# A change to a kernel

A Trainium2 kernel in raw Bass. Each change is traced through the code before it is run; then its result is given, and at the end why.

## The inputs

From the reference program:

~~~python
D_MODEL = 1024
BATCH = 1
SEQ = 256
DEPTH = 1
CHUNK = 64
Q_BLOCK = 128
EPS = 1e-6
FOX_HEADS = 4
FOX_DIM = 128
GDN_HEADS = 4
GDN_DK = 128
GDN_DV = 128
GDN_CONV = 4
SB_HEADS = 4
SB_DIM = 128
MEM_TOKENS = 256
MEM_HEADS = 4
MEM_DIM = 128
D_FF = 2816
FFN_CONV = 3
N_BRANCH = 3
FOX_W = FOX_HEADS * FOX_DIM
GDN_KW = GDN_HEADS * GDN_DK
GDN_VW = GDN_HEADS * GDN_DV
SB_W = SB_HEADS * SB_DIM
MEM_W = MEM_HEADS * MEM_DIM
IN_SPLITS = (
    FOX_W, FOX_W, FOX_W, FOX_HEADS,
    GDN_KW, GDN_KW, GDN_VW, GDN_HEADS, GDN_HEADS, GDN_VW,
    SB_W, SB_W, SB_W,
    N_BRANCH * D_MODEL,
)
N_IN = sum(IN_SPLITS)
RET_WIDTH = D_MODEL // 2
RET_HEADS = 4
RET_HEAD_DIM = RET_WIDTH // RET_HEADS
CONV_WIDTH = D_MODEL - RET_WIDTH
CONV_GROUPS = 8
CONV_K = 3
MIX_WIDTH = RET_WIDTH + CONV_WIDTH
IN_COLS = 4 * RET_WIDTH + 3 * CONV_WIDTH
CHUNK_2 = 128
ROPE_BASE = 10000.0
N_GROUPS = 8
EXPERTS_PER_GROUP = 8
N_EXPERTS = N_GROUPS * EXPERTS_PER_GROUP
TOP_K = 2
MOE_BLOCK = 128
def setup_inputs(seed=0):
    out = dict(first_inputs(seed))
    for name, value in second_inputs(seed + 1).items():
        if name != "x":
            out[name + "_2"] = value
    return out
def setup_inputs(seed=0):
    import zlib
    import numpy as np
    out = dict(_drawn_inputs(seed))
    spreads = {}
    factors = {'fox_qnorm': 5.192,
     'fox_knorm': 7.632,
     'gdn_onorm': 3.56,
     'gate_bias': 8.0,
     'norm_xq': 8.0,
     'norm_mem': 8.0,
     'mq_norm': 8.0,
     'mk_norm': 8.0,
     'ffn_conv_b': 4.565,
     'ret_gn_w_2': 5.577,
     'norm2_w_2': 3.207,
     'router_g_b_2': 8.0,
     'router_e_b_2': 8.0,
     'final_norm_w_2': 2.845}
    for name, (base, spread) in spreads.items():
        noise = np.random.default_rng([zlib.crc32(name.encode()), seed]).standard_normal(out[name].shape)
        drawn = base * np.exp(spread * noise) if base else spread * noise
        out[name] = __import__('jax').numpy.asarray(drawn.astype(out[name].dtype))
    for name, factor in factors.items():
        out[name] = (out[name] * factor).astype(out[name].dtype)
    return out
~~~

## The kernel

This version passes the check below. Parts that the changes do not touch are left out, as marked.

~~~python
from contextlib import ExitStack
import numpy as np
import concourse.bass as bass
from concourse import mybir
ALU = mybir.AluOpType
ACT = mybir.ActivationFunctionType
F32 = mybir.dt.float32
I32 = mybir.dt.int32
BF16 = mybir.dt.bfloat16
F32R = mybir.dt.float32r
AX = mybir.AxisListType.X
P = 128
T = 256
TT = T // P
D = 1024
DC = D // P
# ... lines 17 to 20 left out
E = 64
CAP = 32
GROUP = 4
NG = E // GROUP
MAXPASS = T // CAP
# ... lines 26 to 29 left out
SLOT = 4096
UNIT = 2048
RAW = 5
HIGH = 3
def columns(*parts):
    at, n = {}, 0
    for name, width in parts:
        at[name] = slice(n, n + width)
        n += width
    return at, n
C1, NC1 = columns(("ident", P), ("ones", 256), ("inv1024", P), ("eps", 1), ("before", P), ("slots", CAP),
                  ("outranks", E), ("steps", MAXPASS - 1),
                  ("inv128", P), ("tri", P), ("fox_mask", 384), ("sb_neg", 384), ("sb_mask", 384), ("chunk_mask", P),
                  ("levels", P * len(LEVELS)), ("sel", H * 256), ("negsel", H * P), ("reset", T))
C1_EARLY = C1["inv128"].start
C2, NC2 = columns(("rot", P), ("cosq", T), ("sinq", T), ("cosk", T), ("sink", T), ("decay", H * 384))
SM, NSM = columns(("norm_mix", DC), ("norm_xq", DC), ("norm_mem", DC), ("norm_ffn", DC), ("norm1", DC),
                  ("norm2", DC), ("final", DC), ("fox_q", 1), ("fox_k", 1), ("gdn_o", 1), ("mq", 1), ("mk", 1),
                  ("ret_gn", H), ("gate_b", 3 * DC), ("gdn_conv", 48), ("ffn_conv", 6 * FC), ("ffn_b", 2 * FC),
                  ("conv2", 12), ("rows", 3))
# ... lines 50 to 54 left out
for _j in range(FC // 2):
    UNITS += [f"U{_c}" for _c in (2 * _j + 2, 2 * _j + 3) if _c < FC] + [f"D{_j}"]
# ... lines 57 to 59 left out
ORDER = {name: n for n, name in enumerate(UNITS)}
def program(nc, c1_in, c2_in, sm_in, rb_in, x_in, mem_in, dense_in, rows_w_in, router_w_in, final_w_in, experts_in, out):
    with ExitStack() as ctx:
        sems = {}
        def sem(name):
            if name not in sems:
                sems[name] = ctx.enter_context(nc.semaphore(name))
            return sems[name]
        WORDS = 57128
        arena_at = -(-nc.sbuf_base // 32) * 32
# ... lines 70 to 76 stand in the diff
            assert at + int(np.prod(shape)) <= WORDS, (name, at, shape)
            t = nc.alloc_sbuf_tensor_at(name, [P, *shape], dtype, offset=arena_at + 4 * at)
            return t[(slice(None),) * (1 + len(shape))]
        def rounded(name, at, *shape):
            return placed(name, at, shape, F32R)
        def carve(stage, at, *parts):
            tensors = {}
            for name, *shape in parts:
                tensors[name] = placed(f"{stage}_{name}", at, shape)
                at += int(np.prod(shape))
            return tensors, at
        A, FREE = carve("a", 0, ("gdn_qk", H, 2, T), ("gdn_v", H, T), ("kd", 2 * H, 2, P), ("k_in", 2 * H, P),
                        ("k_tail", 2 * H, P), ("eg", H, T))
        RING = FREE
        raw = carve("w", RING, ("raw", RAW, UNIT))[0]["raw"]
        w_low = rounded("w_low", RING, RAW, UNIT)
# ... lines 93 to 101 stand in the diff
                      ("sb_q", H, T), ("sb_k", H, T), ("sb_v", TT, 512), ("gz", H, T), ("v_in", 2 * H, P),
                      ("state", H, P), ("s", 2, 384), ("pt", 2, 384), ("vnew", 512), ("rows", 6, T), ("tok", TT, 24), ("st", 32), ("rows_w", DC, ROWS_W))
        A.update(AB)
        A["tmp"] = carve("a", _ - DC * ROWS_W, ("tmp", 512))[0]["tmp"]
        A["h"] = carve("a", LATE, ("h", DC, T))[0]["h"]
# ... lines 107 to 112 left out
        CHUNK_ROWS = tuple(slice(c * CHUNK, (c + 1) * CHUNK) for c in range(2))
        A["gsb"] = half(sq[:, 4:8, :].rearrange("p a b -> p (a b)"), 512)
        A["tmp2"] = carve("a", LATE, ("tmp2", 4, 512))[0]["tmp2"]
        W4 = H * T
        ya = rounded("ya_high", LATE + 2 * W4, H, T), rounded("ya_low", LATE + 3 * W4, H, T)
        yc = rounded("yc_high", LATE + 5 * W4, H, T), rounded("yc_low", LATE + 6 * W4, H, T)
        yb = rounded("yb_high", LATE + 9 * W4, H, T), rounded("yb_low", LATE + 8 * W4, H, T)
        M_G = LATE + 4 * W4
        m_gained = rounded("m_gained_high", M_G, DC, T), rounded("m_gained_low", M_G + DC * T, DC, T)
        warm_zero = placed("warm_zero", M_G + 2 * DC * T, (P,), BF16)
        A["mixed"] = carve("a", 0, ("mixed", DC, T))[0]["mixed"]
        mixed = rounded("mixed_high", 3 * W4, DC, T), rounded("mixed_low", 5 * W4, DC, T)
        M, _ = carve("m", LATE, ("mem", DC, T), ("hm_hi", DC, T), ("hm_lo", DC, T), ("q", H, T), ("k", H, T), ("v", TT, 512),
                     ("s", 2, 512), ("pt", 2, 512), ("st", 32), ("sq", H, T), ("sq_q", H, T))
        mem_raw = placed("mem_raw", LATE + 2 * W4, (DC, T))
        mem_sq = placed("mem_sq", LATE + 5 * W4, (DC, T))
        hm = rounded("hm_high", LATE + 2 * W4, DC, T), rounded("hm_low", LATE + 4 * W4, DC, T)
        ym = rounded("ym_high", LATE + 6 * W4, H, T), rounded("ym_low", LATE + 7 * W4, H, T)
        F, _ = carve("f", LATE + DC * T, ("y", 3, 2, T), ("sa", 3, T), ("act", 2, T), ("act_hi", 4, T), ("act_lo", 4, T),
                     ("ym", 5, T), ("g_hi", DC, T), ("g_lo", DC, T), ("up", 2, 2, T))
        F_G = LATE + 8 * W4
        act_high, act_low = rounded("act_high", F_G - 13 * T, 4, T), rounded("act_low", F_G - 9 * T, 4, T)
        f_gained = rounded("f_gained_high", F_G, DC, T), rounded("f_gained_low", F_G + DC * T, DC, T)
        R, _ = carve("r", LATE, ("cat", DC, T), ("q", H, T), ("k", H, T), ("kraw", H, T), ("v", TT, 512), ("qraw", H, T),
                     ("g", H, T), ("gb", H, T), ("gc", H, T), ("pt", 2, 384))
        R_AT = {nm: LATE + DC * T + n * W4 for n, nm in enumerate(("q", "k", "kraw", "v", "qraw", "g", "gb", "gc", "pt"))}
        R["c2"] = carve("r", 0, ("c2", NC2))[0]["c2"]
        v_sums = carve("r", NC2, ("v_sums", 8))[0]["v_sums"]
        cat = rounded("cat_high", LATE + 2 * W4, DC, T), rounded("cat_low", LATE + 4 * W4, DC, T)
        R_G = LATE + DC * T + 6 * W4
        R_END = -(-_ // 8) * 8
        r_gained = rounded("r_gained_high", R_G, DC, T), rounded("r_gained_low", R_END, DC, T)
        X, X_END = carve("x", LATE, ("lg", TT, 72), ("one_g", TT, 8), ("el", TT, E), ("r", TT, 64),
                     ("gate", TT, E), ("member", TT, E), ("rank", TT, E), ("htok", TT, D), ("s", TT, GROUP * CAP),
                     ("sg", TT, GROUP * P), ("xt", DC, P), ("sil", P), ("act", P), ("actT", P), ("yb", T),
                     ("scat", T), ("count", 80))
        X["zero"] = placed("x_zero", X_END, (P,), BF16)
        X_END += P // 2
        X["router_w"] = carve("x", X_END + 3 * SLOT, ("router_w", DC, 72))[0]["router_w"]
        sq_last = half(X["htok"][:, 0, 0:2 * T])
        tok_w = carve("y", 0, ("w", D))[0]["w"]
        tok_sq = carve("y", H_AT + 2 * DC * T, ("sq", TT, 4, T))[0]["sq"]
        tok_out = carve("y", H_AT, ("out", TT, D))[0]["out"]
        tok_st = X["r"].rearrange("p a b -> p (a b)")
# ... lines 157 to 163 stand in the diff
        ident = C("ident")
        class Banks:
            def __init__(self, name, banks):
# ... lines 167 to 192 left out
                eng.sem_inc(sem(f"{self.name}_empty{self.units[unit] % len(self.banks)}"), 1)
            def emptied(self, ins, unit):
                ins.then_inc(sem(f"{self.name}_empty{self.units[unit] % len(self.banks)}"), 1)
        proj = Banks("proj", (0, 1, 2, 3))
        aux = Banks("aux", (4, 5, 6, 7))
        GU_BANK = (6, 4)
# ... lines 199 to 218 stand in the diff
        def loaded(name):
            n = place(name)
            return sem(f"unit_loaded{n}"), 16 * (1 + len([u for u in UNITS[:ORDER[name]] if place(u) == n]))
        WEIGHT_PIECES = {UNITS[0]: 4, UNITS[1]: 2}
# ... lines 223 to 243 left out
        block = ctx.enter_context(nc.Block())
        @block.tensor
        def _(pe):
# ... lines 247 to 254 left out
            def chunk_of(pair, *at):
                return [v[(slice(None), *at)] for v in pair]
# ... lines 257 to 326 left out
            def unit_in_pieces(name, steps):
                n, at = ORDER[name], DC // WEIGHT_PIECES[name]
                ps = half(proj.fill(pe, name))
                w = [v.rearrange("p (k n) -> p k n", k=DC) for v in (high(name), low(name))]
                for k in range(DC):
                    if k in steps:
                        steps[k]()
                    if k % at == 0:
                        pe.wait_ge(sem("w_low"), pieces(n) - WEIGHT_PIECES[name] + k // at + 1)
# ... lines 336 to 342 left out
            pe.wait_ge(sem("consts_loaded"), 16)
# ... lines 344 to 346 left out
            pe.wait_ge(sem("late_consts_loaded"), 48)
            ps = aux.fill(pe, "rows")
            for k in range(DC):
                last = mm(ps[0:ROWS_W, 0:T], A["rows_w"][:, k, :], A["h"][:, k, :], start=(k == 0), stop=(k == DC - 1))
            aux.filled(last, "rows")
# ... lines 352 to 358 left out
            pe.wait_ge(sem("late_consts_loaded"), 48)
            pe.wait_ge(sem("gdn_rows"), 1)
            for unit_name, rows_of in (("tok", ((0, 64), (1, 64))), ("tok_beta", ((2, 32),))):
                ps = aux.fill(pe, unit_name)
                for t in range(TT):
                    for j, (row, base) in enumerate(rows_of):
                        o = (len(rows_of) * t + j) * H
                        last = mm(ps[:, o:o + H], A["rows"][base:base + H, row, t * P:(t + 1) * P],
                                  ident[base:base + H, base:base + H], start=True, stop=True)
# ... lines 368 to 370 left out
            for t in range(TT):
                last = mm(ps[:, t * H:(t + 1) * H], A["rows"][0:H, 3, t * P:(t + 1) * P], ident[0:H, 0:H],
# ... lines 373 to 628 left out
            down_ps = [half(aux.fill(pe, f"down{b}")) for b in range(4)]
            def down(j):
                w = parts(f"D{j}", 2)
                ends = j == FC // 2 - 1
                steps = [(c, n) for c in range(2) for n in range(DC)]
                for c, n in sorted(steps, key=lambda step: step[1] // 2) if ends else steps:
# ... lines 635 to 639 left out
                    if ends and c == 1 and n % 2:
                        aux.filled(last, f"down{n // 2}")
                    elif not ends and n == DC - 1:
                        last.then_inc(sem("ffn_act_used"), 1)
                done[f"D{j}"] = aux.full("down3") if ends else (sem("ffn_act_used"), 2 * j + 2)
            up(2); up(3)
            up(4); down(0)
            up(5); down(1)
            for c in range(4, FC, 2):
# ... lines 649 to 651 left out
                down(c // 2)
# ... lines 653 to 770 left out
            ps = aux.fill(pe, "count")
            mm(ps[:, 0:E], C("ones", n=P), X["member"][:, 0, :], start=True, stop=False)
            aux.filled(mm(ps[:, 0:E], C("ones", n=P), X["member"][:, 1, :], start=False, stop=True), "count")
# ... lines 774 to 777 left out
                              X["s"][:, t, :], start=(t == 0), stop=(t == TT - 1))
                return last
# ... lines 780 to 798 stand in the diff
                                  expert_gu(j, k)[:, :, s * P:(s + 1) * P], start=(k == 0), stop=(k == DC - 1))
# ... lines 800 to 806 stand in the diff
                    gather_pair(1)
                    aux.wait_empty(pe, "rank")
                else:
                    for c in range(DC):
                        last = gather(c, 4 + c // 4, c % 4)
                        if c == 3:
                            last.then_inc(sem("xt_lo"), 1)
# ... lines 814 to 824 stand in the diff
                        last = nc.tensor.transpose(psum[:, 7, 256 + t * P:256 + (t + 1) * P],
                                                   X["sg"][:, t, j * P:(j + 1) * P], ident)
# ... lines 827 to 843 stand in the diff
                        for s in range(4):
# ... lines 845 to 854 stand in the diff
            last.then_inc(sem("moe_done"), 1)
        @block.scalar
        def _(act):
            chain = [0]
            ac = nc.scalar.activation
            def link(ins):
                chain[0] += 1
                ins.then_inc(sem("act_chain"), 1)
                act.wait_ge(sem("act_chain"), chain[0])
            warmed = [0]
            def warm(function):
                n = warmed[0]
                ac(warm_out[0:1, n:n + 1], c1[0:1, C1["eps"]], function)
# ... lines 868 to 878 left out
            def mean_root(name):
                act.wait_ge(*aux.full(f"ms_{name}"))
                ps = psum[:, aux.banks[aux.units[f"ms_{name}"] % len(aux.banks)], :]
                link(ac(sq[:, 0, :], ps[:, T:2 * T], ACT.Sqrt, scale=1.0 / (32 * D), bias=C("eps")))
# ... lines 883 to 908 left out
            act.dma_start(sm, sm_in).then_inc(sem("small_loaded"), 16)
# ... lines 910 to 913 left out
            def first_high(name, q):
                n = UNIT // WEIGHT_PIECES[name]
# ... lines 916 to 931 left out
            act.wait_ge(sem("consts_loaded"), 16)
# ... lines 933 to 938 left out
            for nm, first in (("gq", 0), ("gk", H), ("gv", 2 * H)):
                for u in range(2):
                    if nm == "gv":
                        ps = half(proj.wait(act, f"{nm}{u}"))
                    else:
                        ahead({"gq": "gv1", "gk": f"gz{u}"}[nm], 0)
                        act.wait_ge(sem("up_scaled"), first // 2 + u + 1)
                        ps = A[f"fox_{nm[1]}"][:, 2 * u:2 * u + 2, :]
                    for i in range(2):
                        ch = first + 2 * u + i
# ... lines 949 to 951 left out
            ps = aux.wait(act, "rows")
            rw = A["rows"]
            ac(rw[0:H, 4, :], ps[0:H, 0:T], ACT.Abs, bias=S_("rows", 0, 0, H))
            ac(rw[64:64 + H, 4, :], ps[64:64 + H, 0:T], ACT.Abs, bias=S_("rows", 2, 64, H))
            link(ac(rw[32:32 + H, 2, :], ps[32:32 + H, 0:T], ACT.Sigmoid))
            ac(rw[0:H, 4, :], rw[0:H, 4, :], ACT.Exp, scale=-1.0)
            ac(A["st"][64:64 + H, 30:31], S_("rows", 1, 64, H), ACT.Exp)
# ... lines 959 to 1036 left out
            def solve_evac(lv, c):
                ps = aux.wait(act, f"x{lv}{c}")
                rows = CHUNK_ROWS[c]
# ... lines 1040 to 1193 left out
            def tap(c):
                if c == 5 or c >= 6 and c % 2 == 0:
                    ahead(f"D{c // 2 - 2}")
# ... lines 1197 to 1217 left out
            ahead(f"D{FC // 2 - 2}")
# ... lines 1219 to 1221 left out
            ahead(f"D{FC // 2 - 1}")
# ... lines 1223 to 1301 left out
            ac(X["count"][:, 20:22], ps[:, 0:2], ACT.Sqrt, bias=C("eps")).then_inc(sem("n2_root"), 1)
            act.wait_ge(sem("n2_factor"), 1)
            def keep_htok(hf):
                for t in range(TT):
                    ps = proj.wait(act, f"htok{t}{hf}")
                    ac(X["htok"][:, t, hf * 512:(hf + 1) * 512], ps, ACT.Copy,
                       scale=X["count"][:, 22 + t:23 + t]).then_inc(sem("htok"), 1)
# ... lines 1309 to 1312 left out
            for t in range(TT):
                last = ac(X["r"][:, t, 8:16], X["lg"][:, t, 0:8], ACT.Exp, bias=X["r"][:, t, 1:2],
                          scale=X["count"][:, 22 + t:23 + t], accum_out=X["r"][:, t, 2:3])
            last.then_inc(sem("router_exp"), 1)
            act.wait_ge(sem("expert_max"), 1)
            for t in range(TT):
                last = ac(X["r"][:, t, 40:48], X["r"][:, t, 32:40], ACT.Exp, bias=X["r"][:, t, 4:5],
                          scale=X["count"][:, 22 + t:23 + t])
# ... lines 1321 to 1331 left out
            def group_pass(i, first=False):
                if not first:
                    act.wait_ge(sem("xt_lo"), i + 2)
                    ac(X["xt"][:, 0:4, :], half(psum[:, 4, :], P), ACT.Copy).then_inc(sem("xt_lo_kept"), 1)
                for j in range(GROUP):
                    q = i * GROUP + (j + 1)
                    act.wait_ge(sem("gate_up"), q + 3)
                    ac(X["sil"], psum[:, GU_BANK[j % 2], 0:P], ACT.Silu).then_inc(sem("e_silu"), 1)
                    act.wait_ge(sem("scatter"), q)
                    ac(X["scat"], psum[:, 7, 256:512], ACT.Copy).then_inc(sem("scatter_kept"), 1)
# ... lines 1342 to 1350 stand in the diff
            for t in range(TT):
                last = ac(tok_sq[:, t, :, :], psum[:, 0:4, t * T:(t + 1) * T], ACT.Square, accum_out=tok_st[:, t:t + 1])
            link(last)
            ac(tok_st[:, 2:4], tok_st[:, 0:2], ACT.Sqrt, scale=1.0 / D, bias=C("eps")).then_inc(sem("root_ready"), 1)
        @block.vector
        def _(dve):
            V = nc.vector
            chain = [0]
            def link(ins):
                chain[0] += 1
                ins.then_inc(sem("dve_chain"), 1)
                dve.wait_ge(sem("dve_chain"), chain[0])
# ... lines 1363 to 1414 left out
            def first_low(name, q):
                n = UNIT // WEIGHT_PIECES[name]
# ... lines 1417 to 1439 left out
            def conv(nm, u):
# ... lines 1441 to 1443 left out
                for s in (1, 2, 3):
                    for i in range(2):
                        ch = 2 * n + i
                        o = conv_dst(ch)[:, s:T]
                        ins = V.scalar_tensor_tensor(o, ps[:, i, 0:T - s], S_("gdn_conv", 4 * ch + 3 - s), o,
                                                     ALU.mult, ALU.add)
# ... lines 1450 to 1467 left out
            dve.wait_ge(sem("late_consts_loaded"), 48)
            ps = aux.wait(dve, "rows")
            dve.wait_ge(sem("rows_ln"), 1)
            rw = A["rows"]
            V.tensor_scalar(rw[0:H, 4, :], ps[0:H, 0:T], S_("rows", 0, 0, H), 0.0, ALU.add, ALU.min)
            link(V.tensor_scalar(rw[64:64 + H, 4, :], ps[64:64 + H, 0:T], S_("rows", 2, 64, H), 0.0, ALU.add, ALU.max))
            V.tensor_tensor(rw[0:H, 4, :], rw[0:H, 4, :], rw[0:H, 5, :], ALU.subtract)
            link(V.tensor_tensor(rw[64:64 + H, 4, :], rw[64:64 + H, 4, :], rw[64:64 + H, 5, :], ALU.add))
            aux.emptied(V.tensor_tensor_scan(rw[0:H, 3, :], C("ones", H), rw[0:H, 4, :], 0.0, ALU.mult, ALU.add), "rows")
            link(V.tensor_scalar(rw[64:64 + H, 4, :], rw[64:64 + H, 4, :], A["st"][64:64 + H, 30:31], -1.0, ALU.mult, ALU.mult))
            dve.sem_inc(sem("fox_c"), 1)
            link(V.tensor_tensor_scan(rw[64:64 + H, 0, :], C("reset", H, base=64), rw[64:64 + H, 4, :], 0.0, ALU.mult, ALU.add))
# ... lines 1480 to 1554 left out
            def solve_sub(lv, c, nm):
                ps = aux.wait(dve, f"{nm}{lv}{c}")
                rows = CHUNK_ROWS[c]
# ... lines 1558 to 1799 left out
            for b in range(4):
                ps = aux.wait(dve, f"down{b}")
# ... lines 1802 to 1865 left out
            def conv_taps(u):
                dve.wait_ge(sem("conv_tap"), u + 1)
                for s in (1, 2):
                    for i in range(2):
                        ch = 2 * u + i
                        o = R["cat"][:, H + ch, s:T]
                        last = V.scalar_tensor_tensor(o, R["gc"][:, ch, 0:T - s], S_("conv2", 3 * ch + 2 - s), o,
                                                      ALU.mult, ALU.add)
# ... lines 1874 to 1910 left out
            for i in range(2):
                ps = proj.wait(dve, f"o211_{i}")
                link(V.tensor_tensor(x[:, 6 + i, :], x[:, 6 + i, :], ps[:, 0:T], ALU.add))
# ... lines 1914 to 1920 left out
            V.reciprocal(X["count"][:, 22:24], X["count"][:, 20:22]).then_inc(sem("n2_factor"), 1)
            dve.wait_ge(sem("late_consts_loaded"), 48)
            for t in range(TT):
                ps = aux.wait(dve, f"router{t}")
                last = V.scalar_tensor_tensor(lg[:, t, :], rb, X["count"][:, 20 + t:21 + t], ps[:, 0:72], ALU.mult, ALU.add)
# ... lines 1926 to 1929 left out
            def ahead_of(out, values):
# ... lines 1931 to 1936 left out
                link(V.tensor_reduce(out, pairs, AX, ALU.add))
# ... lines 1938 to 1943 left out
            link(V.tensor_reduce(r[:, :, 32:40], X["el"].rearrange("p t (g e) -> p t e g", e=8), AX, ALU.add))
# ... lines 1945 to 1952 left out
            factor = X["count"][:, 22:24].rearrange("p (a b) -> p a b", b=1)
# ... lines 1954 to 1957 left out
            def ranked(g0, n):
                return V.scalar_tensor_tensor(X["rank"][:, :, g0:g0 + n], half(ps[:, 0:2 * E], E)[:, :, g0:g0 + n], 2.0 * T,
                                              X["member"][:, :, g0:g0 + n], ALU.add, ALU.mult)
            link(ranked(0, GROUP))
# ... lines 1962 to 1965 left out
            placed_at(X["rank"][:, :, 0:GROUP], GROUP).then_inc(sem("placed"), 1)
            link(ranked(GROUP, E - GROUP))
            aux.release(dve, "rank")
            def places(g0):
                for t in range(TT):
                    rk = X["rank"][:, t, bass.ds(g0, GROUP)]
                    last = V.tensor_tensor(half(X["s"][:, t, :], CAP),
                                           C("slots").rearrange("p (a b) -> p a b", a=1).broadcast_to([P, GROUP, CAP]),
                                           rk.rearrange("p (a b) -> p a b", b=1).broadcast_to([P, GROUP, CAP]),
                                           ALU.is_equal)
                last.then_inc(sem("placed"), 1)
            def gated(g0):
                for t in range(TT):
                    gt = X["gate"][:, t, bass.ds(g0, GROUP)]
                    s = X["s"][:, t, :].rearrange("p (a r c) -> p a r c", a=GROUP, r=1).broadcast_to([P, GROUP, 4, CAP])
                    last = V.tensor_tensor(X["sg"][:, t, :].rearrange("p (a r c) -> p a r c", a=GROUP, r=4), s,
                                           gt.rearrange("p (a r c) -> p a r c", r=1, c=1).broadcast_to([P, GROUP, 4, CAP]),
                                           ALU.mult)
                    rk = X["rank"][:, t, bass.ds(g0, GROUP)]
                    last = V.tensor_scalar(rk, rk, -float(CAP), None, ALU.add)
                last.then_inc(sem("places"), 1)
            ps = aux.wait(dve, "count")
            link(V.tensor_reduce(X["count"][:, 0:1], ps[:, 0:E], AX, ALU.max))
# ... lines 1989 to 1996 stand in the diff
            link(V.tensor_tensor(r[:, :, 7:8], r[:, :, 6:7], r[:, :, 2:3], ALU.mult))
            link(V.reciprocal(r[:, :, 7:8], r[:, :, 7:8]))
# ... lines 1999 to 2002 left out
            def group_pass(i, first=False):
                if not first:
                    dve.wait_ge(sem("xt_hi"), i + 2)
                    V.tensor_copy(X["xt"][:, 4:8, :], half(psum[:, 5, :], P)).then_inc(sem("xt_hi_kept"), 1)
                for j in range(GROUP):
# ... lines 2008 to 2014 stand in the diff
                places(g0)
# ... lines 2016 to 2024 stand in the diff
            inverse_root(tok_st[:, 2:4])
            for t in range(TT):
# ... lines 2027 to 2032 left out
        def _(sp):
            for hf in range(2):
                c = slice(hf * DC // 2, (hf + 1) * DC // 2)
                sp.dma_start(x[:, c, :], x_in[:, c, :]).then_inc(sem(f"x_loaded{hf}"), 16)
                c = slice(hf * UNIT // 2, (hf + 1) * UNIT // 2)
                sp.dma_start(raw[:, place(UNITS[0]), c], dense_in[0][:, c]).then_inc(
                    sem("first_half_loaded") if hf == 0 else loaded(UNITS[0])[0], 16)
# ... lines 2040 to 2063 stand in the diff
                    load_early(2, 2000, 4048)
                if n >= RAW:
                    sp.wait_ge(*done[UNITS[n - RAW]])
# ... lines 2067 to 2073 stand in the diff
                    sp.wait_ge(*added(0)(3))
# ... lines 2075 to 2083 stand in the diff
                    load_early(2, EARLY_GU[2] * 1024, 2 * SLOT)
                sp.dma_start(raw[:, place(name), :], dense_in[n]).then_inc(loaded(name)[0], 16)
                if name == "g21":
                    sp.wait_ge(sem("ret_p"), H)
                    load_early(0, 0, EARLY_GU[0] * 1024)
                if name == "o200":
                    sp.wait_ge(sem("ret_o"), H)
                    load_early(2, 4048, EARLY_GU[2] * 1024)
            def load_slot(u):
                raw_at, high_at = UNIT * place(u) - SLOT, UNIT * (ORDER[u] % HIGH)
                assert 0 <= raw_at <= 2 * SLOT - 2 * UNIT
                g = E_W["gu1"].rearrange("p c g f -> p (c g f)")
                load_part(1, raw_at, UNIT, g[:, raw_at:raw_at + UNIT], "gu_loaded1")
# ... lines 2097 to 2113 stand in the diff
            def load_last_slot(i):
                raw_at, n = UNIT * place("o211") - SLOT + i * UNIT // 2, UNIT // 2
                assert ORDER["o211"] % HIGH == 1
                load_part(1, raw_at, n, E_W["gu1"].rearrange("p c g f -> p (c g f)")[:, raw_at:raw_at + n], "gu_loaded1")
                load_part(1, 2 * SLOT + i * n, n, expert_dn[1][:, i, :], "dn_loaded1")
# ... lines 2119 to 2158 stand in the diff
                o = (slice(None), q // 2, slice(q % 2 * 512, (q % 2 + 1) * 512))
                sp.dma_start(out[o], tok_out[o]).then_inc(sem("stored"), 16)
            sp.wait_ge(sem("stored"), 64)
def constants():
    i = np.arange(P)
    c1 = np.zeros((P, NC1), np.float32)
    def put(c, at, name, v):
        c[:, at[name]] = v
    put(c1, C1, "ident", np.eye(P))
    put(c1, C1, "ones", 1.0)
    put(c1, C1, "inv128", 1.0 / P)
    put(c1, C1, "inv1024", 1.0 / D)
    put(c1, C1, "tri", i[:, None] >= i[None, :])
    put(c1, C1, "before", i[:, None] < i[None, :])
    causal = np.where(i[None, :] <= i[:, None], 0.0, NEG)
    put(c1, C1, "fox_mask", np.concatenate([causal, np.zeros((P, P)), causal], 1))
# ... lines 2175 to 2177 left out
    put(c1, C1, "sb_neg", np.where(ok, -1.0, 0.0))
    put(c1, C1, "sb_mask", np.where(ok, 0.0, NEG))
    same = i[:, None] // CHUNK == i[None, :] // CHUNK
    put(c1, C1, "chunk_mask", np.where(same & (i[None, :] >= i[:, None]), 0.0, NEG))
# ... lines 2182 to 2184 left out
    put(c1, C1, "levels", np.concatenate(lv, 1))
    for hd in range(H):
        c1[i % 32 == hd, C1["sel"].start + hd * 256:C1["sel"].start + (hd + 1) * 256] = 1.0
        c1[i % 32 == hd, C1["negsel"].start + hd * P:C1["negsel"].start + (hd + 1) * P] = -1.0
    put(c1, C1, "slots", 2 * T + np.arange(CAP)[None, :])
    n = np.arange(E)
    put(c1, C1, "outranks", np.where(n % 8 < n // 8, 0.0, np.finfo(np.float32).tiny)[None, :])
    put(c1, C1, "reset", (np.arange(T) % CHUNK != 0)[None, :])
    put(c1, C1, "steps", CAP * np.arange(1, MAXPASS)[None, :])
    put(c1, C1, "eps", EPS)
    c2 = np.zeros((P, NC2), np.float32)
    hf = P // 2
# ... lines 2197 to 2214 left out
    return c1, c2
def kernel(**inputs):
# ... lines 2217 to 2222 left out
    def tile(w):
        return w.reshape(-1, P, w.shape[1]).transpose(1, 0, 2)
    c1, c2 = constants()
    sm = np.zeros((P, NSM), f32)
    def put(name, v):
        sm[:, SM[name]] = v
# ... lines 2229 to 2233 left out
    for name, key in (("gdn_conv", "gdn_conv"), ("ffn_conv", "ffn_conv"), ("conv2", "conv_w_2")):
        w = a[key][0]
        put(name, w.reshape(w.shape[0], -1, P).transpose(2, 1, 0).reshape(P, -1))
    r0 = SM["rows"].start
    sm[0:H, r0] = a["fox_fbias"][0]
    sm[64:64 + H, r0 + 1] = a["gdn_a_log"][0]
    sm[64:64 + H, r0 + 2] = a["gdn_dt_bias"][0]
# ... lines 2241 to 2247 left out
    for j, name in enumerate(("ff", "gb", "ga")):
        rows_w[:, :, 32 * j:32 * j + H] = tile(col[name])
    win2, wo2 = a["w_in_2"][0], a["w_o_2"][0]
    dense = np.empty((len(UNITS), P, UNIT), f32)
    def lay(name, w):
        dense[ORDER[name]] = tile(w).reshape(P, UNIT)
        if name == "o211":
            dense[ORDER[name]] = tile(w).reshape(P, DC, 2, P).transpose(0, 2, 1, 3).reshape(P, UNIT)
    def lay_all(name, w, width):
        for u in range(w.shape[1] // width):
# ... lines 2258 to 2260 left out
    for bn, b in enumerate("abc"):
        for hf in range(2):
            lay_all(f"g{b}{hf}", col["gate"][:, bn * D + hf * 512:bn * D + (hf + 1) * 512], 256)
        lay_all(f"o{b}_", a[f"w_o{b}"][0], 512)
    for hf in range(2):
# ... lines 2266 to 2271 left out
    up, dn = a["w_up"][0], a["w_down"][0]
    for c in range(FC):
        lay(f"U{c}", np.concatenate([up[:, c * P:(c + 1) * P], up[:, (FC + c) * P:(FC + c + 1) * P]], 1))
    for j in range(FC // 2):
        lay(f"D{j}", dn[j * 256:(j + 1) * 256])
    for j, name in enumerate(("q2", "k2", "v2", "g2", "gb2", "gc2", "u2")):
        lay_all(name, win2[:, j * 512:(j + 1) * 512], 256)
    router_w = np.ascontiguousarray(tile(np.concatenate(
        [a["router_g_w_2"][0], a["router_e_w_2"][0].transpose(1, 0, 2).reshape(D, E)], 1)))
    rb = np.ascontiguousarray(np.broadcast_to(
        np.concatenate([a["router_g_b_2"][0], a["router_e_b_2"][0].reshape(-1)])[None, :], (P, 72)))
    final_w = np.ascontiguousarray(np.broadcast_to(a["final_norm_w_2"].reshape(1, D), (P, D)).astype(f32))
    experts = np.empty((E, P, 3 * SLOT), f32)
    ev = experts.reshape(E, P, 3, SLOT)
    gub = np.stack([a["w_gate_2"][0], a["w_up_2"][0]], 2).reshape(E, DC, P, 1024).transpose(0, 2, 1, 3)
    ev[:, :, 0] = gub[:, :, 0:4].reshape(E, P, SLOT)
    ev[:, :, 1] = gub[:, :, 4:8].reshape(E, P, SLOT)
    ev[:, :, 2] = a["w_down_2"][0].reshape(E, 4, P, D).transpose(0, 2, 1, 3).reshape(E, P, SLOT)
# ... lines 2290 to 2294 left out
    for name, v in (("c1", c1), ("c2", c2), ("small", sm), ("router_b", rb), ("x_t", features(a["x"])),
# ... lines 2296 to 2298 left out
        args.append(nc.dram_tensor(name, v.shape, mybir.dt.from_np(v.dtype), kind="ExternalInput").ap())
    args.append(nc.dram_tensor("out_t", (P, TT, D), F32, kind="ExternalOutput").ap())
# ... lines 2301 to 2303 left out
    return np.ascontiguousarray(got.transpose(1, 0, 2).reshape(T, D))[None]
~~~

## The check

Each version is built for the chip and then run in the instruction-level simulator with its race detector on. The run must end, and the outputs must be finite and agree with the reference within bounds. A version can fail by a data race, a semaphore race, a deadlock, NaN or inf, wrong values, a read of memory that it has not written, or a refusal by the build. The simulator fills memory that was never written with NaN and refuses most reads of bytes that still belong to an earlier tile.

## Change 1, to the kernel above

~~~diff
--- before.py
+++ after.py
@@ -70,7 +70,7 @@
         arena = ctx.enter_context(nc.sbuf_tensor("arena", [P, WORDS], F32))
         psum = ctx.enter_context(nc.psum_tensor("psum", [P, 8, 512], F32))
         warm_out = ctx.enter_context(nc.sbuf_tensor("warm_out", [P, 16], F32))
-        n_iter_i = ctx.enter_context(nc.sbuf_tensor("n_iter_i", [P, 1], I32))
+        last_pass_i = ctx.enter_context(nc.sbuf_tensor("last_pass_i", [P, 1], I32))
         def half(v, w=T):
             return v.rearrange("p (a b) -> p a b", b=w)
         def placed(name, at, shape, dtype=F32):
@@ -93,9 +93,10 @@
         w_high = rounded("w_high", RING + RAW * UNIT, HIGH, UNIT)
         RINGS_END = RING + (RAW + HIGH) * UNIT
         assert RINGS_END == 6 * SLOT, RINGS_END
-        B, LATE = carve("all", RINGS_END, ("c1", NC1), ("sm", NSM), ("rb", 72), ("x", DC, T), ("h", DC, T), ("h_lo", DC, T),
+        B, LATE = carve("all", RINGS_END, ("c1", C1_EARLY), ("sm", NSM), ("rb", 72), ("c1_late", NC1 - C1_EARLY),
+                        ("x", DC, T), ("h", DC, T), ("h_lo", DC, T),
                         ("sq", DC, T))
-        c1, sm, rb, x, h, sq = (B[k] for k in ("c1", "sm", "rb", "x", "h", "sq"))
+        c1, c1_late, sm, rb, x, h, sq = (B[k] for k in ("c1", "c1_late", "sm", "rb", "x", "h", "sq"))
         H_AT = LATE - 3 * DC * T
         h_high, h_low = rounded("h_high", H_AT, DC, T), rounded("h_low", H_AT + DC * T, DC, T)
         AB, _ = carve("a", LATE, ("t", 2 * H, P), ("u", 2 * H, P), ("fox_q", H, T), ("fox_k", H, T), ("fox_v", TT, 512),
@@ -157,7 +158,8 @@
         def C(name, rows=P, lo=0, n=None, base=0):
             s = C1[name]
             n = s.stop - s.start if n is None else n
-            return c1[base:base + rows, s.start + lo:s.start + lo + n]
+            at = s.start + lo
+            return c1[base:base + rows, at:at + n] if at < C1_EARLY else c1_late[base:base + rows, at - C1_EARLY:at - C1_EARLY + n]
         def S_(name, i=0, base=0, rows=P):
             c = SM[name].start + i
             return sm[base:base + rows, c:c + 1]
@@ -199,20 +201,23 @@
         E_W, E_END = carve("e", 0, *((f"{nm}{b}", *shape) for b in range(2)
                                  for nm, shape in (("gu", (DC, 2, 512)), ("dn", (4, D)))))
         assert E_END == RINGS_END
-        E_W["gu2"] = carve("e", X_END, ("gu2", DC, 2, 512))[0]["gu2"]
-        E_W["dn2"] = carve("e", H_AT + DC * T, ("dn2", 4, D))[0]["dn2"]
-        E_W["gu3_lo"] = carve("e", RINGS_END + C1_EARLY, ("gu3_lo", DC // 2, 2, 512))[0]["gu3_lo"]
-        E_W["gu3_hi"] = carve("e", H_AT - DC * T, ("gu3_hi", DC // 2, 2, 512))[0]["gu3_hi"]
-        E_W["dn3"] = carve("e", X_END + 2 * SLOT, ("dn3", 4, D))[0]["dn3"]
+        EXPERT = 3 * SLOT
+        EXPERT_AT = (0, EXPERT, X_END, LATE - EXPERT)
+        for j in (2, 3):
+            E_W.update(carve("e", EXPERT_AT[j], (f"gu{j}", DC, 2, 512), (f"dn{j}", 4, D))[0])
+        for j in range(GROUP):
+            E_W[f"all{j}"] = carve("e", EXPERT_AT[j], (f"all{j}", EXPERT))[0][f"all{j}"]
         expert_dn = [E_W[f"dn{j}"] for j in range(GROUP)]
+        GU_PIECES = (2, 5, 4, 1)
+        DN_PIECES = (2, 3, 1, 1)
+        SECOND_PIECES = (5, 2, 2, 3)
+        LOADED_BY = [GU_PIECES[j] + SECOND_PIECES[j] - 1 for j in range(GROUP)]
         EARLY_GU = {0: 3, 2: 5}
         assert NC2 <= EARLY_GU[0] * 1024
         assert X_END + 2000 >= R_AT["gb"] and X_END + 4048 >= R_AT["pt"]
         assert R_END <= X_END + EARLY_GU[2] * 1024 + 304
         def expert_gu(j, k):
-            if j < 3:
-                return E_W[f"gu{j}"][:, k, :, :]
-            return E_W["gu3_lo"][:, k, :, :] if k < DC // 2 else E_W["gu3_hi"][:, k - DC // 2, :, :]
+            return E_W[f"gu{j}"][:, k, :, :]
         LAST = len(UNITS) - 1
         def place(name):
             return (ORDER[name] - LAST - 1) % RAW
@@ -780,19 +785,18 @@
             def gather_pair(q):
                 gather(2 * q, 4 + q % 2, 0)
                 gather(2 * q + 1, 4 + q % 2, 1).then_inc(sem("xt_lo" if q < 2 else "xt_hi"), 1)
-            def gate_up(i, j, first=False):
-                loads = {0: 2 if first else 5, 1: 5, 2: 4, 3: 1}[j]
-                pe.wait_ge(sem(f"gu_loaded{j}"), (i + loads) * 16)
+            def gate_up(i, j, first=False, is_last=False):
+                pe.wait_ge(sem(f"gu_loaded{j}"), 16 * GU_PIECES[j] if first else (i + LOADED_BY[j]) * 16)
                 for k in range(DC):
-                    if first and k % 2 == 0:
+                    if first and j == 0 and k % 2 == 0:
                         if k:
                             gather_pair(k // 2 + 1) if k < DC - 2 else None
                         pe.wait_ge(sem("xt_lo_kept" if k < DC // 2 else "xt_hi_kept"), k // 2 % 2 + 1)
                     elif j == 0 and k == DC // 2:
                         pe.wait_ge(sem("xt_hi_kept"), i + 2)
-                    if j == 3 and k == DC // 2:
+                    if j == 3 and k == DC // 2 and (first or is_last):
                         add_zeros(24)
-                        pe.wait_ge(sem("gu_loaded3_hi"), (i + 2) * 16)
+                        pe.wait_ge(sem("gu_loaded3_hi"), 32 if first else 48)
                     for s in range(4):
                         last = mm(half(psum[32 * s:32 * s + 32, GU_BANK[j % 2], 0:256], P),
                                   X["xt"][:, k, CAP * j:CAP * (j + 1)],
@@ -800,7 +804,7 @@
                     if first and j == 0 and k in (1, 3, 5):
                         last.then_inc(sem("gate_up"), 1)
                 last.then_inc(sem("gate_up"), 1)
-            def group_pass(i, first=False):
+            def group_pass(i, first=False, is_last=False):
                 pe.wait_ge(sem("placed"), i + 1)
                 if first:
                     gather_pair(0)
@@ -814,11 +818,11 @@
                     last.then_inc(sem("xt_hi"), 1)
                     pe.wait_ge(sem("xt_lo_kept"), i + 2)
                 gate_up(i, 0, first)
-                gate_up(i, 1)
+                gate_up(i, 1, first)
                 for j in range(GROUP):
                     q = i * GROUP + (j + 1)
                     if j >= 2:
-                        gate_up(i, j)
+                        gate_up(i, j, first, is_last)
                     if j == 0:
                         pe.wait_ge(sem("places"), i + 1)
                     for t in range(TT):
@@ -827,17 +831,23 @@
                     last.then_inc(sem("scatter"), 1)
                     pe.wait_ge(sem("e_act"), q)
                     nc.tensor.transpose(psum[:, GU_BANK[j % 2], 256:384], X["act"], ident).then_inc(sem("e_turned"), 1)
-                    if j == 3:
+                    in_halves = j == 3 and (first or is_last)
+                    if in_halves:
                         add_zeros(16)
                     pe.wait_ge(sem("e_actT"), q)
                     pe.wait_ge(sem("scatter_kept"), q)
-                    pe.wait_ge(sem(f"dn_loaded{j}"), (i + {0: 2, 1: 3, 2: 2, 3: 1}[j]) * 16)
+                    if first:
+                        pe.wait_ge(sem(f"dn_loaded{j}"), 16 * DN_PIECES[j])
+                    elif in_halves:
+                        pe.wait_ge(sem("dn_loaded3"), 32)
                     for c in range(4):
-                        if j == 3 and c == 2:
-                            pe.wait_ge(sem("dn_loaded3_hi"), (i + 1) * 16)
+                        if in_halves and c == 2:
+                            pe.wait_ge(sem("dn_loaded3_hi"), 16 if first else 32)
                         for s in range(4):
                             last = mm(psum[32 * s:32 * s + 32, 7, 0:256], X["actT"][:, CAP * c:CAP * (c + 1)],
                                       expert_dn[j][:, c, s * T:(s + 1) * T], start=(c == 0), stop=(c == 3))
+                        if first and j == 0 and c < 3:
+                            last.then_inc(sem("down"), 1)
                     last.then_inc(sem("down"), 1)
                     pe.wait_ge(sem("e_y"), q)
                     for t in range(TT):
@@ -845,10 +855,11 @@
                             last = mm(psum[:, s, t * T:(t + 1) * T], X["scat"][32 * s:32 * s + 32, t * P:(t + 1) * P],
                                       X["yb"][32 * s:32 * s + 32, :], start=False, stop=False, skip_group_check=True)
             group_pass(0, True)
-            pe.wait_ge(sem("n_iter"), 1)
-            n_iter = pe.value_load(n_iter_i[0:1, 0:1], min_val=NG, max_val=NG * MAXPASS)
-            with pe.Fori(1, n_iter) as i:
+            pe.wait_ge(sem("last_pass"), 1)
+            last_pass = pe.value_load(last_pass_i[0:1, 0:1], min_val=NG - 1, max_val=NG * MAXPASS - 1)
+            with pe.Fori(1, last_pass) as i:
                 group_pass(i)
+            group_pass(last_pass, is_last=True)
             for b in range(4):
                 last = mm(psum[:, b, 0:2], X["zero"][:, 0:P], X["zero"][:, 0:2], start=False, stop=True,
                           skip_group_check=True)
@@ -1342,9 +1353,9 @@
                     act.wait_ge(sem("e_turned"), q)
                     ac(X["actT"], psum[:, GU_BANK[j % 2], 256:384], ACT.Copy).then_inc(sem("e_actT"), 1)
             group_pass(0, True)
-            act.wait_ge(sem("n_iter"), 1)
-            n_iter = act.value_load(n_iter_i[0:1, 0:1], min_val=NG, max_val=NG * MAXPASS)
-            with act.Fori(1, n_iter) as i:
+            act.wait_ge(sem("last_pass"), 1)
+            last_pass = act.value_load(last_pass_i[0:1, 0:1], min_val=NG - 1, max_val=NG * MAXPASS - 1)
+            with act.Fori(1, last_pass + 1) as i:
                 group_pass(i)
             warm(ACT.Sqrt)
             act.wait_ge(sem("moe_done"), 1)
@@ -1989,8 +2000,8 @@
             link(V.tensor_scalar(X["count"][:, 8:8 + MAXPASS - 1], C("steps"), X["count"][:, 0:1], float(NG),
                                  ALU.is_lt, ALU.mult))
             link(V.tensor_reduce(X["count"][:, 1:2], X["count"][:, 8:8 + MAXPASS - 1], AX, ALU.add))
-            link(V.tensor_scalar(X["count"][:, 1:2], X["count"][:, 1:2], float(NG), None, ALU.add))
-            V.tensor_copy(n_iter_i[:, :], X["count"][:, 1:2]).then_inc(sem("n_iter"), 1)
+            link(V.tensor_scalar(X["count"][:, 1:2], X["count"][:, 1:2], float(NG - 1), None, ALU.add))
+            V.tensor_copy(last_pass_i[:, :], X["count"][:, 1:2]).then_inc(sem("last_pass"), 1)
             dve.wait_ge(sem("router_exp"), 2)
             link(V.tensor_tensor(r[:, :, 40:48], r[:, :, 40:48], r[:, :, 56:64], ALU.mult))
             link(V.tensor_reduce(r[:, :, 6:7], r[:, :, 40:48], AX, ALU.add))
@@ -2008,7 +2019,7 @@
                     q = i * GROUP + (j + 1)
                     dve.wait_ge(sem("e_silu"), q)
                     V.tensor_tensor(X["act"], X["sil"], psum[:, GU_BANK[j % 2], P:2 * P], ALU.mult).then_inc(sem("e_act"), 1)
-                    dve.wait_ge(sem("down"), q)
+                    dve.wait_ge(sem("down"), q + 3)
                     V.tensor_copy(X["yb"], psum[:, 7, 0:256]).then_inc(sem("e_y"), 1)
                 g0 = ((i + 1) % NG) * GROUP
                 dve.wait_ge(sem("places"), i + 1)
@@ -2016,9 +2027,9 @@
                 dve.wait_ge(sem("placed"), i + 2)
                 gated(g0)
             group_pass(0, True)
-            dve.wait_ge(sem("n_iter"), 1)
-            n_iter = dve.value_load(n_iter_i[0:1, 0:1], min_val=NG, max_val=NG * MAXPASS)
-            with dve.Fori(1, n_iter) as i:
+            dve.wait_ge(sem("last_pass"), 1)
+            last_pass = dve.value_load(last_pass_i[0:1, 0:1], min_val=NG - 1, max_val=NG * MAXPASS - 1)
+            with dve.Fori(1, last_pass + 1) as i:
                 group_pass(i)
             dve.wait_ge(sem("moe_done"), 1)
             dve.wait_ge(sem("final_w_loaded"), 16)
@@ -2040,24 +2051,15 @@
             def load_part(e, at, n, dst, landed):
                 sp.dma_start(dst, experts_in[bass.ds(e, 1), :, at:at + n].rearrange("a p w -> p (a w)")
                              ).then_inc(sem(landed), 16)
-            def load_gate_up(e, j):
-                load_part(e, 0, 2 * SLOT, E_W[f"gu{j}"].rearrange("p c g f -> p (c g f)"), f"gu_loaded{j}")
             def load_early(j, at, to):
                 load_part(j, at, to - at, E_W[f"gu{j}"].rearrange("p c g f -> p (c g f)")[:, at:to], f"gu_loaded{j}")
-            def load_gate_up3(e, nm):
-                load_part(e, SLOT * (nm == "gu3_hi"), SLOT, E_W[nm].rearrange("p c g f -> p (c g f)"),
-                          "gu_loaded3" if nm == "gu3_lo" else "gu_loaded3_hi")
-            def load_down(e, j):
-                if j < 3:
-                    load_part(e, 2 * SLOT, SLOT, expert_dn[j].rearrange("p c d -> p (c d)"), f"dn_loaded{j}")
-                    return
-                for hf, landed in enumerate(("dn_loaded3", "dn_loaded3_hi")):
-                    load_part(e, 2 * SLOT + hf * UNIT, UNIT,
-                              expert_dn[j][:, 2 * hf:2 * hf + 2, :].rearrange("p c d -> p (c d)"), landed)
+            def load_down_half(e, hf, landed):
+                load_part(e, 2 * SLOT + hf * UNIT, UNIT,
+                          expert_dn[e][:, 2 * hf:2 * hf + 2, :].rearrange("p c d -> p (c d)"), landed)
             for n, name in enumerate(UNITS):
                 if n == RAW:
                     sp.dma_start(A["rows_w"], rows_w_in).then_inc(sem("late_consts_loaded"), 16)
-                    sp.dma_start(c1[:, C1_EARLY:], c1_in[:, C1_EARLY:]).then_inc(sem("late_consts_loaded"), 16)
+                    sp.dma_start(c1_late, c1_in[:, C1_EARLY:]).then_inc(sem("late_consts_loaded"), 16)
                     sp.dma_start(rb, rb_in).then_inc(sem("late_consts_loaded"), 16)
                 if name == "o211":
                     sp.wait_ge(sem("cat"), H)
@@ -2067,7 +2069,7 @@
                 if n == 0:
                     continue
                 if n == 2:
-                    sp.dma_start(c1[:, 0:C1_EARLY], c1_in[:, 0:C1_EARLY]).then_inc(sem("consts_loaded"), 16)
+                    sp.dma_start(c1, c1_in[:, 0:C1_EARLY]).then_inc(sem("consts_loaded"), 16)
                 if n == ORDER["oa_1"] + RAW:
                     sp.dma_start(mem_raw, mem_in).then_inc(sem("mem_loaded"), 16)
                 if name == "U4":
@@ -2075,9 +2077,9 @@
                     sp.dma_start(R["c2"], c2_in).then_inc(sem("c2_loaded"), 16)
                     sp.dma_start(X["router_w"], router_w_in).then_inc(sem("c2_loaded"), 16)
                 if name == "U12":
-                    load_down(3, 3)
+                    load_part(2, 2 * SLOT, SLOT, expert_dn[2].rearrange("p c d -> p (c d)"), "dn_loaded2")
                 if name == "U16":
-                    load_gate_up3(3, "gu3_lo")
+                    load_early(3, 0, SLOT)
                 if name == "U20":
                     load_early(0, EARLY_GU[0] * 1024, 2 * SLOT)
                 if n == ORDER["k21"] + RAW:
@@ -2097,17 +2099,14 @@
                 if high_at == 0:
                     load_part(1, 3 * UNIT, UNIT, g[:, 3 * UNIT:], "gu_loaded1")
                 else:
-                    load_down_half(1, high_at // UNIT - 1)
-            def load_down_half(e, hf):
-                load_part(e, 2 * SLOT + hf * UNIT, UNIT, expert_dn[e][:, 2 * hf:2 * hf + 2, :].rearrange("p c d -> p (c d)"),
-                          f"dn_loaded{e}")
+                    load_down_half(1, high_at // UNIT - 1, "dn_loaded1")
             sp.wait_ge(*done["g21"])
-            load_down_half(2, 0)
-            load_down_half(0, 0)
+            load_down_half(3, 0, "dn_loaded3")
+            load_down_half(0, 0, "dn_loaded0")
             sp.wait_ge(sem("cat"), 2 * H)
             load_early(2, 0, 2000)
             sp.wait_ge(*done["o200"])
-            load_down_half(0, 1)
+            load_down_half(0, 1, "dn_loaded0")
             for u in ("o201", "o210"):
                 sp.wait_ge(*done[u])
                 load_slot(u)
@@ -2119,40 +2118,47 @@
             sp.wait_ge(*proj.full("o211_0"))
             load_last_slot(0)
             sp.wait_ge(sem("sq_read"), 1)
-            load_down_half(2, 1)
+            load_down_half(3, 1, "dn_loaded3_hi")
             sp.wait_ge(*done["o211"])
             load_last_slot(1)
-            g = E_W["gu3_hi"].rearrange("p c g f -> p (c g f)")
+            g = E_W["gu3"].rearrange("p c g f -> p (c g f)")
             sp.wait_ge(*proj.full(f"htok{TT - 1}1"))
-            load_part(3, SLOT + UNIT, UNIT, g[:, UNIT:], "gu_loaded3_hi")
+            load_part(3, SLOT + UNIT, UNIT, g[:, SLOT + UNIT:], "gu_loaded3_hi")
             sp.wait_ge(sem("x_kept"), 4)
-            load_part(3, SLOT, UNIT, g[:, 0:UNIT], "gu_loaded3_hi")
-            def load_next(e, i, j):
-                sp.wait_ge(sem("gate_up"), i * GROUP + j)
-                if j < 3:
-                    load_gate_up(e, j)
-                else:
-                    load_gate_up3(e, "gu3_lo")
-                    load_gate_up3(e, "gu3_hi")
-                sp.wait_ge(sem("down"), i * GROUP + (j - 3))
-                load_down(e, j)
-            g = E_W["gu0"].rearrange("p c g f -> p (c g f)")
+            load_part(3, SLOT, UNIT, g[:, SLOT:SLOT + UNIT], "gu_loaded3_hi")
+            def load_second(j, at, to):
+                load_part(GROUP + j, at, to - at, E_W[f"all{j}"][:, at:to], f"gu_loaded{j}")
             for q in range(4):
                 sp.wait_ge(sem("gate_up"), q + 1)
-                load_part(GROUP, q * UNIT, UNIT, g[:, q * UNIT:(q + 1) * UNIT], "gu_loaded0")
+                load_second(0, q * UNIT, (q + 1) * UNIT)
             sp.wait_ge(sem("gate_up"), GROUP + 1)
-            load_gate_up(GROUP + 1, 1)
+            load_second(1, 0, 2 * SLOT)
             for j in range(2):
-                sp.wait_ge(sem("down"), j + 1)
-                load_down(GROUP + j, j)
+                sp.wait_ge(sem("down"), j + 4)
+                load_second(j, 2 * SLOT, EXPERT)
             for j in range(2, GROUP):
-                load_next(GROUP + j, 1, j)
-            sp.wait_ge(sem("n_iter"), 1)
-            n_iter = sp.value_load(n_iter_i[0:1, 0:1], min_val=NG, max_val=NG * MAXPASS)
-            with sp.Fori(2, n_iter) as i:
+                sp.wait_ge(sem("gate_up"), GROUP + j)
+                if j == 3:
+                    load_second(3, 0, SLOT)
+                load_second(j, SLOT if j == 3 else 0, 2 * SLOT)
+                sp.wait_ge(sem("down"), j + 4)
+                load_second(j, 2 * SLOT, EXPERT)
+            def load_expert(i, j):
+                sp.wait_ge(sem("down"), i * GROUP + j)
+                load_part(sp.snap((i % NG) * GROUP + j), 0, EXPERT, E_W[f"all{j}"], f"gu_loaded{j}")
+            sp.wait_ge(sem("last_pass"), 1)
+            last_pass = sp.value_load(last_pass_i[0:1, 0:1], min_val=NG - 1, max_val=NG * MAXPASS - 1)
+            with sp.Fori(2, last_pass) as i:
                 for j in range(GROUP):
-                    load_next(sp.snap((i % NG) * GROUP + j), i, j)
-            sp.wait_ge(sem("gate_up"), n_iter * GROUP + 3)
+                    load_expert(i, j)
+            for j in range(GROUP - 1):
+                load_expert(last_pass, j)
+            sp.wait_ge(sem("down"), last_pass * GROUP + 3)
+            e = sp.snap((last_pass % NG) * GROUP + 3)
+            for at, n, landed in ((0, SLOT, "gu_loaded3"), (SLOT, SLOT, "gu_loaded3_hi"), (2 * SLOT, UNIT, "dn_loaded3"),
+                                  (2 * SLOT + UNIT, UNIT, "dn_loaded3_hi")):
+                load_part(e, at, n, E_W["all3"][:, at:at + n], landed)
+            sp.wait_ge(sem("gate_up"), last_pass * GROUP + (GROUP + 3))
             sp.dma_start(tok_w, final_w_in).then_inc(sem("final_w_loaded"), 16)
             for q in range(4):
                 sp.wait_ge(sem("result"), q + 1)
~~~

### Trace

1. Hunks in order.
- `n_iter_i` renamed `last_pass_i`.
- `c1` cut to C1_EARLY; `c1_late` placed after `rb`; `C()` picks the tensor.
- Experts 2 and 3 become contiguous: EXPERT_AT = (0, 12288, X_END, LATE-12288); new aliases `all{j}`; piece counts.
- PE `gate_up`/`group_pass`: `first` for every j, `is_last`, new load waits, three extra `down` increments, peeled last pass.
- ACT, DVE: `Fori(1, last_pass + 1)`; count adds NG-1; DVE `down` wait q+3.
- SP: early loads of dn2/dn3 swapped, `load_second`, `load_expert`, last pass in pieces.

2. Layout in words. C1_EARLY = 128+256+128+1+128+32+64+7 = 744. `EXPERT_AT[3]` = LATE-12288; x,h,h_lo,sq fill the last 8192, so x starts at LATE-8192 and H_AT = LATE-6144.
- gu3[0:4096] = LATE-12288..LATE-8192, the tail of `c1_late`. Known late widths: 128+128+3·384+128+1024+512+256 = 3328, plus `128*len(LEVELS)`; LEVELS is left out. It needs 6 levels to reach 4096. The old `gu3_lo` took 4096 words from C1_EARLY and could not cover `sm` (read after U16 for `conv2`), so `c1_late` has at least 4096 words and gu3 stays clear of `rb` and `sm`.
- gu3[4096:8192] = x,h, same as old `gu3_hi`.
- dn3 = h_lo,sq, the old dn2 place; dn2 = X_END+8192, the old dn3 place.
- `router_w` at X_END+12288 lies just past all2. Totals do not change.

3. Early loads against those bytes. U12 loads dn2 to the address old dn3 took at U12. U16 `load_early(3, 0, SLOT)` overwrites late constants as before; if `c1_late` exceeded 4096 the tail would include `reset`, whose printed reader is the GDN row scan, ahead of the FFN units. `load_down_half(3,0)` after `done["g21"]` writes h_lo; half 1 after `sq_read` writes sq; both match the old dn2 waits. `g[:, SLOT+UNIT:]` is h after `htok`, `g[:, SLOT:SLOT+UNIT]` is x after `x_kept` 4.

4. `C()` edge: `inv128` has at = 744, not below C1_EARLY, so `c1_late[0:128]`. No name straddles the cut. Printed direct use `c1[0:1, C1["eps"]]` is column 512. Direct uses in left-out lines cannot be seen.

5. First-pass counts.
- gu0: g21, U20 = 2. gu1: two `load_slot` (2 raw parts, plus one extra for the unit with high_at 0) and two `load_last_slot` = 5. gu2: 2000-4048, 5120-end, 4048-5120, 0-2000 = 4. gu3: 1; gu3_hi 2, wait 32.
- dn0 2; dn1 3 (one half in `load_slot`, two last slots); dn2 1; dn3 1 (wait 16); dn3_hi 1 (wait 16).
All equal GU_PIECES and DN_PIECES.

6. Second-pass counts. `load_second`: j0 4+1 = 5; j1 1+1 = 2; j2 `(0, 2*SLOT)` + down = 2; j3 3. LOADED_BY = (6, 6, 5, 3). At i=1 PE waits 7, 7, 6, 4 times 16, which equals totals 2+5, 5+2, 4+2, 1+3: every piece, down part included. Each later pass adds one `load_expert`: i=2 waits 8, 8, 7, 5.

7. `down` count. Pass 0, j0 gives 3+1 = 4; expert q ends at q+3. DVE waits q+3: 4 for q=1. SP `down >= j+4` is the end of pass-0 expert j. `load_expert(i,j)` waits 4i+j; pass i-1 expert j has q = 4(i-1)+j+1, ends at 4i+j. For i=2, j=0: 8 = q 5 + 3. That increment sits on the last down matmul, after the gate_up matmuls of j; the Trainium skill, PSUM, states that matmuls complete in program order, so all reads of `all{j}` are over.

8. `gate_up` count: pass 0 j0 gives 1..4, j1 5, j2 6, j3 7. SP waits q+1, 5, then GROUP+j = 6, 7: each matches. Pieces q·2048 cover k = 2q, 2q+1, released at k = 1, 3, 5, 7.

9. Deadlock? PE order per pass: gu0, gu1, dn0, dn1, gu2, dn2, gu3, dn3. SP second-load order: gate_up 1..5, down 4, 5, gate_up 6, down 6, gate_up 7, down 7; all are met in pass 0 without a second load. In the loop, loads for pass i need only pass i-1 downs. `first and j == 0` keeps `gather_pair` out of j = 1..3. `xt_hi_kept` i+2 remains for j=0 later. No cycle.

10. Can a wait be met by a later DMA on the same semaphore? The Trainium skill, DMA, warns that two DMAs in flight on one semaphore fill each other's count.
- `gu_loaded0 >= 32` in pass 0: second pieces issue after gate_up 1, which follows that wait.
- gu1 80, gu2 64, gu3 16: second loads wait gate_up 5, 6, 7, each after the wait.
- Wait (i+LOADED_BY)·16: the next load of j waits `down` 4(i+1)+j, raised after that wait in pass i.
- `dn_loaded*` get no increments in middle passes.
Every wait is the full total issued so far.

11. Last pass, L = last_pass = 15 + 16m; old n_iter-1. PE `Fori(1,L)` plus peel, ACT/DVE 1..L, SP 2..L-1 plus peel: same trips. j<3: `load_expert(L,j)` gives (L+LOADED_BY)·16, covering dn too, so no dn wait is needed. j=3: wait `down` 4L+3 is the end of pass L-1 expert 3. gu_loaded3 reaches (L+3)·16 with the low half, read for k<4; gu3_hi 32→48 for k≥4; dn3 16→32 for c=0,1 (2048 words); dn3_hi 16→32 for c=2,3. All four match. The final `gate_up >= 4L+7` is the last gate_up; `tok_w` (words 0..1023) overwrites gu0, last read earlier, and the load into all0 was awaited by PE before that. dn0 at 8192 is untouched.

12. Aliases. `all{j}` overlaps `gu{j}`/`dn{j}` under another name: written as `all`, read as `gu`/`dn` after the waits of step 6. Each DMA writes the whole range before the read, and the data layout gu(2·SLOT) then dn(SLOT) equals `ev[:, :, 0..2]`. These are placed tensors in one arena, not pool tiles, like `raw` against `gu1`. After the MoE, `tok_out` at H_AT overlaps all3 and is written after `moe_done`, past every expert-3 read. `sq_last` lives in `htok`.

13. Build. A full expert row is 12288·4 = 49152 bytes, under 64 KiB, SP queue, fp32, no cast. `last_pass + 1`, `last_pass * GROUP + 3` and `(last_pass + LOADED_BY) * 16` are register expressions of the same form as `n_iter * GROUP + 3` and `(i + loads) * 16`. `last_pass` stays live across the loop and three more `snap` values are taken; the register budget is something the Trainium skill does not say. `add_zeros` (body left out) is dropped only in middle passes; the final zero matmuls keep `stop=True`, and adding zeros changes no sum.

14. Weighing. Counts, addresses and waits close in every traced place. The riskiest new access is the whole-expert overwrite `load_expert` into `all{j}`, closed by `sp.wait_ge(sem("down"), i * GROUP + j)`, which equals q+3 of the previous pass. Residual risk lies in left-out uses of `c1` and in register use in the peeled pass. The forecast is a pass.

Verdict before the run: it passes the check (chance of passing: 80 in 100).

### Result

The version read memory that it had not written, or went out of bounds.

~~~text
RuntimeError: Attempt to read data for sbuf tensor e_gu0_169 (id: 129) accessed memory that's potentially conflicting with
  - e_all0_177 (line 78, 
~~~

## Trying a fix

The message names a read through e_gu0_169 (id 129) of bytes that conflict with e_all0_177; line 78 belongs to e_all0_177, and the list is cut there. Step 12 saw this alias and wrongly allowed it. The change carved `all0` at word 0, over `gu0` and `dn0`. After `gate_up` 1 to 4, `load_second` writes words 0 to 8191 through `E_W["all0"]`, so those bytes belong to that tensor. PE still reads them through `expert_gu(0, k)`, which returns `gu0`; pass 1 is the likely place. Waits do not change ownership. A repair can give each expert one tensor for every load and read. Making `gu` and `dn` views of `all` at their definition keeps the single-DMA loads and mends the same slip in experts 1, 2 and 3 and in every `dn`.

~~~diff
--- before.py
+++ after.py
@@ -199,13 +199,13 @@
         aux = Banks("aux", (4, 5, 6, 7))
         GU_BANK = (6, 4)
-        E_W, E_END = carve("e", 0, *((f"{nm}{b}", *shape) for b in range(2)
-                                 for nm, shape in (("gu", (DC, 2, 512)), ("dn", (4, D)))))
-        assert E_END == RINGS_END
         EXPERT = 3 * SLOT
+        assert 2 * EXPERT == RINGS_END
         EXPERT_AT = (0, EXPERT, X_END, LATE - EXPERT)
-        for j in (2, 3):
-            E_W.update(carve("e", EXPERT_AT[j], (f"gu{j}", DC, 2, 512), (f"dn{j}", 4, D))[0])
+        E_W = {}
         for j in range(GROUP):
-            E_W[f"all{j}"] = carve("e", EXPERT_AT[j], (f"all{j}", EXPERT))[0][f"all{j}"]
+            whole = carve("e", EXPERT_AT[j], (f"all{j}", EXPERT))[0][f"all{j}"]
+            E_W[f"all{j}"] = whole
+            E_W[f"gu{j}"] = whole[:, 0:2 * SLOT].rearrange("p (c g f) -> p c g f", g=2, f=512)
+            E_W[f"dn{j}"] = whole[:, 2 * SLOT:EXPERT].rearrange("p (c d) -> p c d", d=D)
         expert_dn = [E_W[f"dn{j}"] for j in range(GROUP)]
         GU_PIECES = (2, 5, 4, 1)
~~~

Every expert load and matmul now names one tensor per expert, so no expert read meets bytes owned by another name. Word offsets are unchanged: 8·2·512 words of `gu`, then 4·1024 of `dn`, make 12288, and twice that is `RINGS_END`. No semaphore count moves. The new risks are a flattening of a split view that the build refuses, and a fault in the later passes or the peeled last pass that the stopped run never reached. Both look small beside the traced counts. Chance of passing: 86 in 100.

The patched version passed the check.

The run confirms that with one tensor per expert the conflict is gone and no later pass raises another fault; it was not run on a chip. The patch renames only: addresses, DMAs and waits are as before, so the check is quiet while the program does the same. It gives up no overlap and no part of the change. Experts 1 to 3 and `dn` were mended alongside, which no run tested alone. One tensor for each expert is not the only repair: separate `gu` and `dn` tensors, each loaded through its own name, also pass the check, as experts 0 to 2 did before the change.

## Why change 1 failed

The rule that decides the case comes from the check and the message: most reads, this matmul's among them, are refused while their bytes belong to another placed tensor, whatever the semaphores say. Before the change the second-pass pieces went in through `g = E_W["gu0"].rearrange("p c g f -> p (c g f)")`, the tensor that the matmuls read, and `load_down` wrote through `expert_dn[j]`.

Only the checker objects. Pass 1 waits for (1 + 6)·16 = 112 on `gu_loaded0`, which is all 2 + 5 DMAs, and the Trainium skill's page on DMA states that the full increment means that the data has landed.

The trace in hindsight. Step 12 assumed, unchecked, that ownership concerns pool tiles only. Its comparison with `raw` and `gu1` was false: `load_slot` writes those bytes through `E_W["gu1"]` before `gu1` is read, so writer and reader agree. `placed` calls `nc.alloc_sbuf_tensor_at` for each name, which makes `all0` and `gu0` separate tensors. Step 14 then ranked the overwrite wait as the main risk.

A minor correction: step 13's "three more `snap` values" are four, three from the peeled `load_expert` calls and one for `e`. Step 3's condition on the length is not needed: `reset` ends `c1_late`, so gu3 covers it at any length. The semaphore counts of steps 5 to 11 recount correctly, and the patched version passed with them unchanged.

To carry over. When a change adds a separately placed tensor over existing ones, check for every read that the last write to those bytes used the same tensor; for most reads, correct waits and equal addresses do not satisfy the simulator when the names differ.
